# A change to a kernel

A Trainium2 kernel in raw Bass. Each change is traced through the code before it is run; then its result is given, and at the end why.

## The inputs

From the reference program:

~~~python
D_MODEL = 1024
BATCH = 1
SEQ = 256
DEPTH = 2
GRID_W = 64
N_MIXERS = 2
NORM_EPS = 1e-6
ROPE_THETA = 10000.0
RET_HEADS = 4
RET_DK = 256
RET_DV = 512
RET_QK = RET_HEADS * RET_DK
RET_V = RET_HEADS * RET_DV
RET_CHUNK = 128
ATT_HEADS = 8
ATT_KV_HEADS = 2
ATT_HD = 128
ATT_GROUP = ATT_HEADS // ATT_KV_HEADS
ATT_Q = ATT_HEADS * ATT_HD
ATT_KV = ATT_KV_HEADS * ATT_HD
Q_BLOCK = 128
D_FF = 2816
N_EXPERTS = 8
TOP_K = 2
D_FF_EXPERT = 3584
kernel_name = 'hybrid_retention_gqa_moe_adaln_encoder'
_drawn_inputs = setup_inputs
def setup_inputs(seed: int = 0) -> dict:
    key = jax.random.key(seed)
    ks = iter(jax.random.split(key, 40))
    D = D_MODEL
    def nrm(shape, scale):
        return jax.random.normal(next(ks), shape, jnp.float32) * scale
    def gain(n):
        return 1.0 + nrm((n,), 0.02)
    a = 5.0 + jnp.arange(RET_HEADS, dtype=jnp.float32)
    base_logit = jnp.log(2.0 ** a - 1.0)
    inp = {}
    inp['x'] = nrm((BATCH, SEQ, D), 1.0)
    inp['c'] = nrm((BATCH, D), 1.0)
    inp['l0_ada_w'] = nrm((D, 6 * D), 0.5 * D ** -0.5)
    inp['l0_ada_b'] = nrm((6 * D,), 0.01)
    inp['l0_norm1_g'] = gain(D)
    inp['l0_norm2_g'] = gain(D)
    inp['l0_ret_w_in'] = nrm((D, 2 * RET_QK + 2 * RET_V), D ** -0.5)
    inp['l0_ret_decay_logit'] = base_logit[None, :] + nrm((2, RET_HEADS), 0.01)
    inp['l0_ret_gn_g'] = gain(RET_V)
    inp['l0_ret_w_out'] = nrm((RET_V, D), RET_V ** -0.5)
    inp['l0_ffn_w_gate'] = nrm((D, D_FF), D ** -0.5)
    inp['l0_ffn_w_up'] = nrm((D, D_FF), D ** -0.5)
    inp['l0_ffn_w_down'] = nrm((D_FF, D), D_FF ** -0.5)
    inp['l1_ada_w'] = nrm((D, 6 * D), 0.5 * D ** -0.5)
    inp['l1_ada_b'] = nrm((6 * D,), 0.01)
    inp['l1_norm1_g'] = gain(D)
    inp['l1_norm2_g'] = gain(D)
    inp['l1_attn_w_qkv'] = nrm((D, ATT_Q + 2 * ATT_KV), D ** -0.5)
    inp['l1_attn_q_norm_g'] = gain(ATT_HD)
    inp['l1_attn_k_norm_g'] = gain(ATT_HD)
    inp['l1_attn_w_out'] = nrm((ATT_Q, D), ATT_Q ** -0.5)
    inp['l1_moe_w_router'] = nrm((D, N_EXPERTS), D ** -0.5)
    inp['l1_moe_b_router'] = nrm((N_EXPERTS,), 0.01)
    inp['l1_moe_w_gate'] = nrm((N_EXPERTS, D, D_FF_EXPERT), D ** -0.5)
    inp['l1_moe_w_up'] = nrm((N_EXPERTS, D, D_FF_EXPERT), D ** -0.5)
    inp['l1_moe_w_down'] = nrm((N_EXPERTS, D_FF_EXPERT, D), D_FF_EXPERT ** -0.5)
    inp['final_ada_w'] = nrm((D, 2 * D), 0.5 * D ** -0.5)
    inp['final_ada_b'] = nrm((2 * D,), 0.01)
    inp['final_norm_g'] = gain(D)
    return inp
def setup_inputs(seed=0):
    import zlib
    import numpy as np
    out = dict(_drawn_inputs(seed))
    spreads = {}
    factors = {'l0_ada_b': 3.97,
     'l0_norm1_g': 5.802,
     'l0_norm2_g': 5.995,
     'l0_ret_gn_g': 6.686,
     'l1_ada_b': 4.733,
     'l1_norm1_g': 8.0,
     'l1_norm2_g': 18.632,
     'l1_attn_q_norm_g': 8.0,
     'l1_attn_k_norm_g': 8.0,
     'l1_moe_b_router': 29.209,
     'final_ada_b': 4.39,
     'final_norm_g': 7.756}
    for name, (base, spread) in spreads.items():
        noise = np.random.default_rng([zlib.crc32(name.encode()), seed]).standard_normal(out[name].shape)
        drawn = base * np.exp(spread * noise) if base else spread * noise
        out[name] = jnp.asarray(drawn.astype(out[name].dtype))
    for name, factor in factors.items():
        out[name] = (out[name] * factor).astype(out[name].dtype)
    return out
~~~

## The kernel

This version passes the check below. Parts that the changes do not touch are left out, as marked.

~~~python
from contextlib import ExitStack
import numpy as np
import concourse.bass as bass
from concourse import mybir
P = 128
D = 1024
SEQ = 256
TT = SEQ // P
KT = D // P
GRID_W = 64
RH, RDK, RDV = 4, 256, 512
RQK, RV = RH * RDK, RH * RDV
# ... lines 13 to 28 left out
RING = 6
# ... lines 30 to 35 left out
N_FF = FF // FCH
# ... lines 37 to 52 left out
AC = 512
AK = KT // 2
A_IN = 8
A_FIN = A_IN
A_L1 = A_FIN + 4
A_FF = A_L1
A_AT = A_FF + N_FF - 1
A_END = A_AT + 2
# ... lines 61 to 71 left out
def shape_constants():
# ... lines 73 to 75 left out
    c[:, C_TRI:C_TRI + P] = np.triu(np.ones((P, P)), 1)
# ... lines 77 to 81 left out
        for half in range(2):
# ... lines 83 to 98 left out
def encoder(nc, x, l0_ada_w, l0_ada_b, l0_norm2_g, l0_ret_w_in, l0_ret_decay_logit,
            l0_ret_gn_g, l0_ret_w_out, l0_ffn_w_gate, l0_ffn_w_up, l0_ffn_w_down, l1_ada_w, l1_ada_b,
            l1_norm1_g, l1_norm2_g, l1_attn_w_qkv, l1_attn_q_norm_g, l1_attn_k_norm_g, l1_attn_w_out,
            l1_moe_w_router, l1_moe_b_router, l1_moe_w_gate, l1_moe_w_up, l1_moe_w_down,
            final_ada_w, final_ada_b, final_norm_g, consts, dist, columns, out):
    ctx = ExitStack()
    with ctx:
        base = (nc.sbuf_base + 31) // 32 * 32
        top = [0]
        def at(name, shape, offset, dt=F32):
            return nc.alloc_sbuf_tensor_at(name, [P] + shape, dt, offset=base + 4 * offset)
        def sb(name, shape, dt=F32):
            o = top[0]
            n = int(np.prod(shape))
            top[0] = o + (n + 7) // 8 * 8
            return at(name, shape, o, dt)
        def sem(name):
            return ctx.enter_context(nc.semaphore(name))
        stage = sb("stage", [RING, UW])
        lo = at("lo", [RING, UW], 0, F32R)
        hi = sb("hi", [HRING, UW], F32R)
        ada_at = top[0]
# ... lines 121 to 127 stand in the diff
        vecs = at("vecs", [4, KT], mods_at)
        pm = at("pm", [4, KT], mods_at + 4 * KT)
        xr = at("xr", [TT, D], mods_at + 3 * D)
        xs = sb("xs", [TT, D])
        h_at = top[0]
        hs = sb("hs", [TT, D])
        gn = at("gn", [RV], h_at)
        g_at = top[0]
        normg = sb("normg", [D])
        ropet = at("ropet", [3, 256], g_at)
        xT1 = at("xT1", [AK, SEQ], g_at)
        rqk = [None] * RH
        cst = sb("cst", [C_N])
        cact = sb("cact", [KT])
        ssq = sb("ssq", [TT])
        root = sb("root", [TT])
        rstd = sb("rstd", [TT])
        warm = sb("warm", [8])
        declog = sb("declog", [2 * RH])
        decexp = sb("decexp", [2 * RH])
        decln = sb("decln", [2 * RH])
        gstat = sb("gstat", [8, 6])
        gmv = sb("gmv", [8, 2])
        groot = sb("groot", [8])
        grstd = sb("grstd", [8])
        comb = sb("comb", [TT, E])
        meta = sb("meta", [2 * N_TAB + 8], I32)
        R = top[0]
        KW = 256
        hT_hi = at("hT_hi", [KT, SEQ], R, F32R)
        hT_lo = at("hT_lo", [KT, SEQ], R + 8 * KW, F32R)
        squares1 = at("squares1", [TT, D], R)
        squares = at("squares", [TT, D], R + 28 * KW)
        pre_w = [at(f"pre_w{i}", [KT, 2, HALF], R + 32 * i * KW) for i in range(2)]
# ... lines 162 to 168 left out
        yT_hi = at("yT_hi", [2 * KT, SEQ], R + 16 * KW, F32R)
        yT_lo = at("yT_lo", [2 * KT, SEQ], R + 32 * KW, F32R)
# ... lines 171 to 176 stand in the diff
        faT_hi = at("faT_hi", [2, SEQ], R + 20 * KW, F32R)
        faT_lo = at("faT_lo", [2, SEQ], R + 22 * KW, F32R)
# ... lines 179 to 233 left out
        assert base + 4 * (R + 64 * KW) <= nc.sbuf_usable_end, (base + 4 * (R + 64 * KW), nc.sbuf_usable_end)
        bank = ctx.enter_context(nc.psum_tensor("bank", [P, 8, 512], F32))
# ... lines 236 to 241 stand in the diff
        iota = cst[:, C_IOTA:C_IOTA + P]
        eps = cst[:, C_EPS:C_EPS + 1]
# ... lines 244 to 259 left out
        xT_out = sem("xT_out")
        h0_hi = sem("h0_hi")
# ... lines 262 to 267 stand in the diff
        const_in = sem("const_in")
        x_in = [sem(f"x_in{t}") for t in range(TT)]
# ... lines 270 to 352 left out
        e_lo = sem("e_lo")
# ... lines 354 to 366 stand in the diff
        y_sent = sem("y_sent")
# ... lines 368 to 404 left out
        def _(sp):
            sp.sem_inc(w_used, RING)
            for i in range(2):
                sp.sem_inc(a_free[i], 1)
            sp.sem_inc(a_sum, 2)
            sp.sem_inc(a_out, 1)
            sp.sem_inc(proj_out, 3)
            sp.sem_inc(y_sent, 1)
            sp.sem_inc(scale_done, 1)
            sp.sem_inc(h_ready, TT)
            sp.sem_inc(tr_done, 4)
            sp.sem_inc(hT_hi_done, 4)
            sp.sem_inc(hT_done, 4)
            sp.sem_inc(g_tr, 1)
            def load(b, src, more=0):
                sp.wait_ge(w_used, b + more + 1)
                nk = src.shape[1]
                dst_ap = stage[:, b % RING, :].rearrange("p (k n) -> p k n", k=nk)
                for ks in (slice(0, nk // 2), slice(nk // 2, nk)):
                    sp.dma_start(dst_ap[:, ks, :], src[:, ks, :]).then_inc(w_load[b % RING], 16)
            def load_pair(b, k0, cols, more=0):
                sp.wait_ge(w_used, b + more + 1)
                dst_ap = stage[:, b % RING, :].rearrange("p (k g n) -> p k g n", k=4, g=2)
                for g, wv in enumerate((fg_v, fu_v)):
                    sp.dma_start(dst_ap[:, :, g, :], wv[:, k0:k0 + 4, cols]).then_inc(w_load[b % RING], 16)
            def load_ada(c, half, w, bias, col, more=0):
                sp.wait_ge(a_free[half], c + 1 + more)
                sp.dma_start(ada_w[:, half], rows(w)[:, AK * half:AK * half + AK, bass.ds(col, AC)]).then_inc(a_load[half], 16)
                if half == 0:
                    sp.dma_start(ada_b[0:1, :], bias.unsqueeze(0)[:, bass.ds(col, AC)]).then_inc(a_load[half], 16)
# ... lines 435 to 450 left out
            sp.sem_inc(w_load[0], 16)
# ... lines 452 to 459 left out
            for u in range(4, 2 * N_IN):
                load_in(u)
                for a in ((u - 6,) if 6 <= u < 8 else (u - 8,) if 10 <= u else ()):
                    load_ada(a // 2, a % 2, l0_ada_w, l0_ada_b, 2 * D + (a // 2) * AC)
# ... lines 464 to 466 left out
            def load_fin(i):
                load_ada(A_FIN + i // 2, i % 2, final_ada_w, final_ada_b, (i // 2) * AC)
# ... lines 469 to 525 left out
            for half in range(2):
                load_ada(A_AT, half, l1_ada_w, l1_ada_b, (A_AT - A_L1) * AC)
            chunks(0, 0, 1, 4)
            load_ada(A_AT + 1, 0, l1_ada_w, l1_ada_b, (A_AT + 1 - A_L1) * AC)
            chunks(0, 0, 4, 5)
            load_ada(A_AT + 1, 1, l1_ada_w, l1_ada_b, (A_AT + 1 - A_L1) * AC)
# ... lines 532 to 544 left out
        def _(pool):
# ... lines 546 to 555 left out
            def rotate(x1, x2, co, si, shape, tmp, last):
# ... lines 557 to 561 left out
                nc.gpsimd.tensor_tensor(x1, ta, tb, ALU.subtract)
# ... lines 563 to 619 left out
            pool.wait_ge(y_zero, 32)
            with pool.Fori(1, passes) as w:
# ... lines 622 to 628 stand in the diff
                pool.wait_ge(g_tr, w)
                pool.wait_ge(snext_done, w * 2 - 1)
                pool.sem_inc(grow_free, 1)
# ... lines 632 to 636 left out
                pool.sem_inc(y_go, 1)
# ... lines 638 to 643 left out
                pool.sem_inc(y_sent, 1)
                nc.gpsimd.tensor_copy(sidx[:, 0:1], snext[:, 0:1]).then_inc(sidx_done, 1)
            pool.wait_ge(g_tr, passes)
            pool.sem_inc(grow_free, 1)
            pool.wait_ge(scale_done, 5)
            m = pool.value_load(meta[0:1, 2 * N_TAB + 1:2 * N_TAB + 2], min_val=0, max_val=3) * UNITS_ITEM
            for t in range(TT):
                for r, dst_ap in enumerate((moe[:, t, :], ysec[t][:, :])):
                    pool.wait_ge(w_used, m + (RING + U_END - 36 + 6 * (2 * t + r)))
                    pool.sem_inc(y_go, 1)
                    pool.dma_start(dst_ap, yv[r, :, t, :]).then_inc(y_in, 16)
# ... lines 655 to 659 left out
        def _(act):
# ... lines 661 to 665 left out
            def high(b, more=0, occ=0):
                act.wait_ge(w_load[b % RING], 32 * (b // RING + 1) + occ * 32)
                if b not in (U_FF + 1, U_QKV + 1):
                    act.wait_ge(w_used, RING + b - HRING + 1 + more)
                nc.scalar.copy(hi_of(b), stage[:, b % RING, :]).then_inc(hi_done, 1)
# ... lines 671 to 676 stand in the diff
                if s != 3 and tiles[0] == 0:
                    nc.scalar.activation(warm[:, s:s + 1], eps, ACT.Sqrt)
                for t in tiles:
                    if after[t]:
                        act.wait_ge(resid, after[t])
                    nc.scalar.activation((squares1 if s == 1 else squares)[:, t, :], xs[:, t, :], ACT.Square,
                                         accum_out=ssq[:, t:t + 1]).then_inc(s_link, 1)
                n_link[0] += len(tiles)
                for i, t in enumerate(tiles):
                    act.wait_ge(s_link, n_link[0] - len(tiles) + 1 + i)
                    nc.scalar.activation(root[:, t:t + 1], ssq[:, t:t + 1], ACT.Sqrt, scale=1.0 / D, bias=eps).then_inc(root_done, 1)
            def high_T(s, tiles=(0, 1)):
                for i in range(2 * tiles[0], 2 * tiles[-1] + 2):
                    act.wait_ge(tr_done, 4 * s + i + 1)
                    t, g = i // 2, i % 2
                    nc.scalar.copy(hT_hi[:, 4 * g:4 * g + 4, t * P:(t + 1) * P],
# ... lines 693 to 697 left out
            for t in range(TT):
                act.wait_ge(x_in[t], 16)
                nc.scalar.activation(bank[:, 5:7, :].rearrange("p b n -> p (b n)"), xs[:, t, :], ACT.Square,
                                     accum_out=ssq[:, t:t + 1]).then_inc(s_link, 1)
                n_link[0] += 1
                act.wait_ge(s_link, n_link[0])
                nc.scalar.activation(root[:, t:t + 1], ssq[:, t:t + 1], ACT.Sqrt, scale=1.0 / D, bias=eps).then_inc(root_done, 1)
            for t in range(TT):
                act.wait_ge(p_rstd, t + 1)
                nc.scalar.activation(xr[:, t, :], xs[:, t, :], ACT.Copy, scale=rstd[:, t:t + 1]).then_inc(xr_done, 1)
            act.wait_ge(xr_tr, 1)
            for n, b in enumerate((5, 6, 3, 7)):
                nc.scalar.copy((xT0, xT1)[n // 2][:, 2 * (n % 2):2 * (n % 2) + 2, :],
# ... lines 711 to 719 left out
            def take_chunk(cc):
                act.wait_ge(w_used, RING + U_RET + in_ends(cc) + 1)
                for t in range(TT):
                    src = bank[:, PAIRS[cc % 3][t], :]
                    if cc < 8:
                        ins = nc.scalar.copy(proj[:, cc, t, :], src)
# ... lines 726 to 728 left out
            def q_take(h):
# ... lines 730 to 732 left out
                nc.scalar.copy(rqk[h][:, 0], bank[:, 4 if h else 7, :].rearrange("p (k n) -> p k n", k=2)).then_inc(qT_done, 1)
            def k_take(h):
                act.wait_ge(qk_tr, 2 * h + 2)
                nc.scalar.copy(rqk[h][:, 1], bank[:, 5 if h else 0, :].rearrange("p (k n) -> p k n", k=2)).then_inc(kT_done, 1)
# ... lines 737 to 740 left out
            nc.scalar.copy(hi[:, 0, 0:UW // 2], stage[:, 0, 0:UW // 2]).then_inc(hi_half, 1)
            act.wait_ge(w_load[0], 32)
            nc.scalar.copy(hi[:, 0, UW // 2:UW], stage[:, 0, UW // 2:UW]).then_inc(hi_done, 1)
# ... lines 744 to 747 left out
            for u in range(4, 2 * N_IN + 1):
# ... lines 749 to 754 left out
                if u >= 14 and u % 2 == 0:
                    c = (u - 12) // 2
                    ada_take(c, mod_at(2 * D + c * AC))
# ... lines 758 to 775 left out
            def y_take(h):
                act.wait_ge(y_done, 2 * h + 2)
                act.wait_ge(st_done, 2 * h + 2)
                for t in range(TT):
                    nc.scalar.copy(proj[:, 4 + h, t, :], bank[:, (7, 2)[t], :]).then_inc(yraw_done, 1)
            def y_high(h):
                for t in range(TT):
                    act.wait_ge(y_tr, 2 * h + t + 1)
                    nc.scalar.copy(yT_hi[:, 4 * h:4 * h + 4, t * P:(t + 1) * P],
                                   bank[:, 4 + t, :].rearrange("p (k n) -> p k n", k=4)).then_inc(yT_hi_done, 1)
            ada_take(A_IN - 1, mod_at(2 * D + (A_IN - 1) * AC))
# ... lines 787 to 806 left out
            def fin_take(a):
                if a:
                    act.wait_ge(row_out, 16 * a)
# ... lines 810 to 821 stand in the diff
                cols = slice(n * CB, (n + 1) * CB)
                link(nc.scalar.activation(halfsq[:, :], xs[:, t, cols], ACT.Square, accum_out=gstat[:, t, n:n + 1]))
            nc.scalar.activation(warm[:, 1:2], eps, ACT.Sqrt)
            for t in range(TT):
# ... lines 826 to 828 left out
                nc.scalar.activation(root[:, t:t + 1], gstat[:, t, 1:2], ACT.Sqrt, scale=1.0 / D,
                                     bias=gstat[:, 4 + t, 0:1]).then_inc(root_done, 1)
                high_T(1, (t,))
            def f_silu_step(cc):
                act.wait_ge(w_used, RING + U_FF + 2 if isinstance(cc, int) and cc == 0 else cc * 3 + (RING + U_FF + 1))
                act.wait_ge(f_act, cc)
                nc.scalar.activation(fsil[:, :, :], bank[:, 0:2, 0:FCH], ACT.Silu).then_inc(f_silu, 1)
            def f_high_act(cc, dst=faT_hi):
                act.wait_ge(f_tr, cc + 1)
                nc.scalar.copy(dst[:, :, :], bank[:, 2, :].rearrange("p (k n) -> p k n", k=2)).then_inc(f_hi, 1)
            def f_chunk(it, q, pair):
# ... lines 840 to 845 stand in the diff
                    ada_take(A_FF + q - 2, mod_at(it * (2 * AC) + (q - 2) * AC), it * 2)
# ... lines 847 to 858 stand in the diff
            high(U_QKV + 1)
            ada_take(A_AT - 2, mod_at((A_AT - 2 - A_L1) * AC))
# ... lines 861 to 869 left out
            def aq_take(i):
                act.wait_ge(aq_tr, i + 1)
                dst_ap = akT[:, :, :] if i == 0 else aqT[:, 2 * i - 2:2 * i, :]
                nc.scalar.copy(dst_ap, bank[:, AQ_BANK[i], :].rearrange("p (k n) -> p k n", k=2)).then_inc(aq_out, 1)
# ... lines 874 to 882 left out
            def pT_take(h):
# ... lines 884 to 886 left out
                nc.scalar.copy(probT[:, h % 2], bank[:, 6, :].rearrange("p (k n) -> p k n", k=2)).then_inc(at_pT, 1)
            def o_take(h):
                act.wait_ge(at_o, h + 1)
                nc.scalar.copy(oT_hi[:, h, :], bank[:, O_BANK[h], 0:SEQ]).then_inc(o_hi, 1)
            def high_o(k):
                b = U_AOUT + k
                act.wait_ge(w_load[b % RING], 32 * (b // RING + 1))
                nc.scalar.copy(hi_o(k), stage[:, b % RING, :]).then_inc(hi_done, 1)
            def qkv_copy(i):
                n = QKV_ORDER[i]
                act.wait_ge(w_used, RING + U_QKV + 2 * i + 2)
                for t in range(TT):
                    nc.scalar.copy(qkv[:, t, n * CB:(n + 1) * CB], bank[:, QKV_BANK[i][t], :]).then_inc(qkv_out, 1)
# ... lines 900 to 922 left out
            ada_take(A_AT - 1, mod_at((A_AT - 1 - A_L1) * AC))
# ... lines 924 to 929 left out
            for h in range(AH):
# ... lines 931 to 939 left out
                if h == 4:
                    act.wait_ge(r_in, 32)
                    nc.scalar.copy(wr_hl[:, :, 0:E], wr[:, :, :]).then_inc(r_w, 1)
# ... lines 943 to 946 left out
            def copy_rows(t):
                act.wait_ge(h_ready, 2 * 3 + t + 1)
                act.dma_start(h_dram[t * P:(t + 1) * P, :], hs[:, t, :]).then_inc(hrow_out, 16)
                nc.scalar.copy(hh[:, t, :], hs[:, t, :]).then_inc(hh_done, 1)
            def high_e(b, more=0, occ=0):
                act.wait_ge(w_load[b % RING], 32 * (b // RING + 1) + occ * 32)
                nc.scalar.copy(hi_e(b), stage[:, b % RING, :]).then_inc(hi_done, 1)
# ... lines 954 to 969 left out
            def take_gathered(w):
                act.wait_ge(gath, w * 2 + 1)
                nc.scalar.copy(hg_hi[:, :, :], bank[:, 6:8, :].rearrange("p b (k n) -> p (b k) n", k=4)).then_inc(hg_hi_done, 1)
            def take_rows(w):
                act.wait_ge(g_tr, w + 1)
                act.wait_ge(w_used, w * UNITS_ITEM + (RING + U_MOE - 4))
                nc.scalar.copy(hg_hi[:, :, :], bank[:, 6:8, :].rearrange("p b (k n) -> p (b k) n", k=4)).then_inc(hg_hi_done, 1)
            def take_index(w, first=False):
                act.wait_ge(put_tr, w + 1)
                if first:
                    nc.scalar.copy(ix[:, 0:24], bank[:, 3, 0:24]).then_inc(put_done, 1)
                else:
                    act.wait_ge(gidx_done, w)
                    act.wait_ge(snext_done, w * 2)
                    nc.scalar.copy(ix[:, 0:9], bank[:, 3, 0:9]).then_inc(put_done, 1)
# ... lines 985 to 988 left out
            def e_high_act(n, dst=eaT_hi):
                act.wait_ge(e_tr, n + 1)
                nc.scalar.copy(dst[:, :, :], bank[:, 2, :].rearrange("p (k n) -> p k n", k=4)).then_inc(e_hi, 1)
            def take_down(n):
                act.wait_ge(dn_w, n + 1)
                cols = slice(n * CB, (n + 1) * CB)
                nc.scalar.copy(dn_hi[:, cols], dnw[n][:, :]).then_inc(dn_hi_done, 1)
            def take_out(w, used):
                act.wait_ge(w_used, used)
                act.wait_ge(y_sent, w)
                nc.scalar.copy(yout[:, :], bank[:, 4:6, :].rearrange("p b n -> p (b n)")).then_inc(dn_out, 1)
# ... lines 1000 to 1021 left out
            for j in range(2, N_EC - 1):
                chunk(U_MOE - 2 + 6 * j, j, 0, 0)
                if j > 3:
                    ada_take(A_AT + j - 4, mod_at((A_AT + j - 4 - A_L1) * AC))
# ... lines 1026 to 1055 left out
            nc.scalar.copy(ix[:, 30:31], bank[:, 3, SEQ:SEQ + 1])
            nc.scalar.copy(put[:, 0:SEQ], bank[:, 3, 0:SEQ]).then_inc(put_done, 1)
# ... lines 1058 to 1068 left out
        def _(dve):
# ... lines 1070 to 1073 left out
                dve.wait_ge(v_link, n_link[0])
            def low(b, more=0):
# ... lines 1076 to 1082 stand in the diff
                acc = ada_acc[:, c % 2, :]
                for j in range(AK):
                    k = AK * half + j
                    ins = nc.vector.scalar_tensor_tensor(out=acc, in0=ada_w[:, half, j, :], scalar=cact[:, k:k + 1],
                                                         in1=acc if k else ada_b[:, :], op0=ALU.mult, op1=ALU.add)
                    if k < KT - 1:
                        ins.then_inc(a_step, 1)
                        dve.wait_ge(a_step, (KT - 1) * c + k + 1 + more * (KT - 1))
# ... lines 1091 to 1096 stand in the diff
                dve.wait_ge(g_in, 16 * s)
                if took:
                    dve.wait_ge(a_out, 1 + took)
                nc.vector.scalar_tensor_tensor(out=m[:, 1, :], in0=m[:, 1, :], scalar=1.0, in1=normg[:, :],
                                               op0=ALU.add, op1=ALU.mult).then_inc(scale_done, 1)
            def norm(s, after=(0, 0)):
# ... lines 1103 to 1111 left out
                for t in range(TT):
# ... lines 1113 to 1115 left out
                    link(nc.vector.reciprocal(rstd[:, t:t + 1], root[:, t:t + 1]))
                    nc.vector.scalar_tensor_tensor(out=hs[:, t, :], in0=hs[:, t, :], scalar=rstd[:, t:t + 1],
                                                   in1=m[:, 0, :], op0=ALU.mult, op1=ALU.add).then_inc(h_ready, 1)
            def low_T(s, tiles=(0, 1)):
                for i in range(2 * tiles[0], 2 * tiles[-1] + 2):
                    dve.wait_ge(hT_hi_done, 4 * s + i + 1)
                    t, g = i // 2, i % 2
                    nc.vector.tensor_tensor(hT_lo[:, 4 * g:4 * g + 4, t * P:(t + 1) * P],
                                            bank[:, 4 + i, :].rearrange("p (k n) -> p k n", k=4),
                                            hT_hi[:, 4 * g:4 * g + 4, t * P:(t + 1) * P].bitcast(F32),
                                            ALU.subtract).then_inc(hT_done, 1)
            def residual(s, order, used):
                m = mods[:, s % 2, 2]
                for (n, t, src), u in zip(order, used):
                    cols = slice(n * CB, (n + 1) * CB)
                    if u is None:
# ... lines 1132 to 1136 left out
            def pre(half, ks):
                acc = pre_sum(half)
                for k in ks:
                    dve.wait_ge(pre_load[half * KT + k], 16)
                    if k == 0:
                        ins = nc.vector.tensor_scalar(acc, pre_w[half][:, k], cact[:, k:k + 1], None, ALU.mult)
                    else:
                        ins = nc.vector.scalar_tensor_tensor(out=acc, in0=pre_w[half][:, k], scalar=cact[:, k:k + 1],
                                                             in1=acc, op0=ALU.mult, op1=ALU.add)
# ... lines 1146 to 1162 left out
            def low_pre(half, k):
                j = AK * half + k
                dve.wait_ge(h0_hi, j + 1)
                nc.vector.tensor_tensor(hT_lo[:, j, :], yT[:, k, :], hT_hi[:, j, :].bitcast(F32),
                                        ALU.subtract).then_inc(h0_done, 1)
            dve.wait_ge(c_act, 1)
            pre(0, range(0, 1))
            for t in range(TT):
                dve.wait_ge(root_done, t + 1)
                ins = nc.vector.reciprocal(rstd[:, t:t + 1], root[:, t:t + 1])
# ... lines 1173 to 1175 left out
            nc.vector.tensor_tensor(lo[:, 0, 0:UW // 2], stage[:, 0, 0:UW // 2], hi[:, 0, 0:UW // 2].bitcast(F32), ALU.subtract)
            dve.wait_ge(hi_done, 1)
            nc.vector.tensor_tensor(lo[:, 0, UW // 2:UW], stage[:, 0, UW // 2:UW], hi[:, 0, UW // 2:UW].bitcast(F32),
                                    ALU.subtract).then_inc(lo_done, 1)
# ... lines 1180 to 1203 left out
            for u in range(6, 2 * N_IN):
                low(U_RET + u)
                if u < 8:
                    ada(0, u - 6)
# ... lines 1208 to 1212 left out
                elif u < 7 + 2 * A_IN:
                    ada((u - 7) // 2, (u - 7) % 2)
            def fin(i):
                ada(A_FIN + i // 2, i % 2)
# ... lines 1217 to 1233 left out
            def gate(i):
# ... lines 1235 to 1238 left out
                link(nc.vector.tensor_scalar(y, y, gmv[:, i, 0:1], grstd[:, i:i + 1], ALU.subtract, ALU.mult))
                nc.vector.tensor_tensor(g, y, g, ALU.mult).then_inc(gated, 1)
            def low_y(i):
# ... lines 1242 to 1244 left out
                nc.vector.tensor_tensor(yT_lo[:, 4 * h:4 * h + 4, t * P:(t + 1) * P],
                                        bank[:, 4 + t, :].rearrange("p (k n) -> p k n", k=4),
                                        yT_hi[:, 4 * h:4 * h + 4, t * P:(t + 1) * P].bitcast(F32),
                                        ALU.subtract).then_inc(yT_done, 1)
# ... lines 1249 to 1274 left out
            low(U_ROUT + 3)
            fin(2)
# ... lines 1277 to 1289 stand in the diff
                link(nc.vector.tensor_tensor(hs[:, t, cols], src, mods[:, s % 2, 2, cols], ALU.mult))
            def seam_add(t, n):
# ... lines 1292 to 1296 left out
            def seam_shift(s, t):
                dve.wait_ge(root_done, 2 * s + t + 1)
                link(nc.vector.reciprocal(rstd[:, t:t + 1], root[:, t:t + 1]))
                for n in range(2):
                    cols = slice(n * CB, (n + 1) * CB)
                    nc.vector.scalar_tensor_tensor(out=hs[:, t, cols], in0=hs[:, t, cols], scalar=rstd[:, t:t + 1],
# ... lines 1303 to 1329 left out
            def f_low_act(cc, dst=faT_lo, part=faT_hi):
                dve.wait_ge(f_hi, cc + 1)
                nc.vector.tensor_tensor(dst[:, :, :], bank[:, 2, :].rearrange("p (k n) -> p k n", k=2),
                                        part[:, :, :].bitcast(F32), ALU.subtract).then_inc(f_lo, 1)
            def f_units(it, q, between=None):
                b = U_FF + 2 + 3 * q
                cc = it * 2 + 1 + q
                low(b, it * 6)
                f_mul(cc - 1)
                if between is not None:
                    between()
                low(b + 1, it * 6)
                f_low_act(cc - 1)
# ... lines 1343 to 1352 stand in the diff
            with dve.Fori(1, last) as it:
                for q in range(2):
                    f_units(it, q)
                    ada_slot(it, q)
            f_units(last, 0)
            ada_slot(last, 0)
            scale(2, A_L1 + 4)
# ... lines 1360 to 1365 stand in the diff
            low(U_QKV + 1)
            def seam_scale(s, t, after):
# ... lines 1368 to 1386 left out
            def ada_step(c, k):
# ... lines 1388 to 1390 left out
                if k == 0:
                    dve.wait_ge(a_sum, c + 1)
                acc = ada_acc[:, c % 2, :]
                ins = nc.vector.scalar_tensor_tensor(out=acc, in0=ada_w[:, half, k % AK, :], scalar=cact[:, k:k + 1],
                                                     in1=acc if k else ada_b[:, :], op0=ALU.mult, op1=ALU.add)
# ... lines 1396 to 1398 left out
                else:
                    ins.then_inc(a_acc, 1)
                    dve.wait_ge(a_acc, c + 1)
                if k % AK == AK - 1:
                    dve.sem_inc(a_free[half], 1)
# ... lines 1404 to 1408 left out
            def head_rope(first, m, tab, ready):
# ... lines 1410 to 1420 left out
                nc.vector.tensor_tensor(x[:, :, :, 0, :], c[:, :, :, 0, :], sn[:, :, :, 1, :], ALU.subtract)
# ... lines 1422 to 1428 left out
            def low_o(k):
                b = U_AOUT + k
                dve.wait_ge(hi_done, b + 1)
                nc.vector.tensor_tensor(lo[:, b % RING, :], stage[:, b % RING, :], hi_o(k).bitcast(F32),
                                        ALU.subtract).then_inc(lo_done, 1)
            low(U_QKV + 2)
            for k in range(2):
                ada_step(A_AT - 1, k)
            low(U_QKV + 3)
            for k in range(2, 5):
                ada_step(A_AT - 1, k)
# ... lines 1440 to 1447 left out
            for k in range(5, KT):
                ada_step(A_AT - 1, k)
# ... lines 1450 to 1466 left out
            def o_low(h):
                dve.wait_ge(o_hi, h + 1)
                nc.vector.tensor_tensor(oT_lo[:, h, :], bank[:, O_BANK[h], 0:SEQ], oT_hi[:, h, :].bitcast(F32),
                                        ALU.subtract).then_inc(o_lo, 1)
# ... lines 1471 to 1495 left out
            nc.vector.tensor_tensor(wr_hl[:, :, E:2 * E], wr[:, :, :], wr_hl[:, :, 0:E].bitcast(F32), ALU.subtract).then_inc(r_w, 1)
# ... lines 1497 to 1518 left out
            def rows_low(t):
                dve.wait_ge(hh_done, t + 1)
                nc.vector.tensor_tensor(hl[:, t, :], hs[:, t, :], hh[:, t, :].bitcast(F32), ALU.subtract).then_inc(hl_done, 1)
            def low_e(b, more=0):
                dve.wait_ge(hi_done, b + 1 + more)
                nc.vector.tensor_tensor(lo[:, b % RING, :], stage[:, b % RING, :], hi_e(b).bitcast(F32),
                                        ALU.subtract).then_inc(lo_done, 1)
# ... lines 1526 to 1550 left out
            nc.vector.tensor_tensor(rsm[:, :, 4, 0:1], rsm[:, :, 1, 1:2], rsm[:, :, 1, 0:1], ALU.subtract).then_inc(r_d, 1)
# ... lines 1552 to 1573 left out
            def low_rows(w):
                dve.wait_ge(hg_hi_done, w + 1)
                nc.vector.tensor_tensor(hg_lo[:, :, :], bank[:, 6:8, :].rearrange("p b (k n) -> p (b k) n", k=4),
                                        hg_hi[:, :, :].bitcast(F32), ALU.subtract).then_inc(hg_lo_done, 1)
            def e_low_act(n, dst=eaT_lo, part=eaT_hi):
                dve.wait_ge(e_hi, n + 1)
                nc.vector.tensor_tensor(dst[:, :, :], bank[:, 2, :].rearrange("p (k n) -> p k n", k=4),
                                        part[:, :, :].bitcast(F32), ALU.subtract).then_inc(e_lo, 1)
# ... lines 1582 to 1603 left out
            def low_down(n):
                dve.wait_ge(dn_hi_done, n + 1)
                cols = slice(n * CB, (n + 1) * CB)
                nc.vector.tensor_tensor(dn_lo[:, cols], dnw[n][:, :], dn_hi[:, cols].bitcast(F32),
                                        ALU.subtract).then_inc(dn_done, 1)
# ... lines 1609 to 1643 left out
            for j in range(2, N_EC - 1):
                b, i = U_MOE - 2 + 6 * j, 4 * (j - 2)
                low_e(b)
                ada_step(A_AT + (i) // KT, (i) % KT)
                e_mul(j - 1, RING + b - 2)
                low_e(b + 1)
                ada_step(A_AT + (i + 1) // KT, (i + 1) % KT)
                low_e(b + 2)
                low_e(b + 3)
                ada_step(A_AT + (i + 2) // KT, (i + 2) % KT)
                e_low_act(j - 1)
                low_e(b + 4)
                ada_step(A_AT + (i + 3) // KT, (i + 3) % KT)
# ... lines 1657 to 1721 left out
        def _(pe):
            mm = nc.tensor.matmul
            def ada_sum(c, more=0):
# ... lines 1725 to 1730 stand in the diff
            def turn(s, tiles=(0, 1), halves=None):
                for i in range(2 * tiles[0], 2 * tiles[-1] + 2):
                    t, g = i // 2, i % 2
                    if halves is not None and g == 0:
# ... lines 1735 to 1741 left out
            def three(dst_ap, a_hi, a_lo, w_hi, w_lo, first, last):
                mm(dst_ap, a_hi, w_hi, start=first, stop=False)
                mm(dst_ap, a_hi, w_lo, start=False, stop=False)
                return mm(dst_ap, a_lo, w_hi, start=False, stop=last)
# ... lines 1746 to 1750 left out
            def product(b, more, nk, k0, lhs_hi, lhs_lo, dsts, first, last, hT_from=None, tell=False, each=None, between=None):
                h, l = unit(b, nk, more)
                for t, dst_ap in enumerate(dsts):
                    if t and between is not None:
                        between()
                    if hT_from is not None:
                        pe.wait_ge(hT_done, 4 * hT_from + 2 * t + k0 // 4 + 1)
                    for k in range(nk):
                        if t == 0 and each is not None:
                            pe.wait_ge(each, k0 + k + 1)
                        tok = slice(t * P, (t + 1) * P)
                        ins = three(dst_ap, lhs_hi[:, k0 + k, tok], lhs_lo[:, k0 + k, tok], h[:, k, :], l[:, k, :],
# ... lines 1763 to 1767 left out
            def sum_pre(half):
                pe.wait_ge(p_acc, half + 1)
                for j in range(2 * AK):
                    ins = mm(bank[:, COL_BANK[half], j:j + 1], pre_sum(half)[:, j // AK, (j % AK) * P:(j % AK + 1) * P],
                             ones[:, 0:1], start=True, stop=True)
# ... lines 1773 to 1804 left out
            for u in range(2 * N_IN):
# ... lines 1806 to 1811 left out
                if u == 8:
                    ada_sum(0)
                if u >= 11 and u % 2:
                    ada_sum((u - 9) // 2)
            def scores(h):
# ... lines 1817 to 1820 left out
                for jt in range(TT):
                    for k in range(2):
                        ins = mm(bank[:, 6, jt * SEQ:(jt + 1) * SEQ], rqk[h][:, 1, k, jt * P:(jt + 1) * P],
                                 rqk[h][:, 0, k, :], start=(k == 0), stop=(k == 1))
                ins.then_inc(sc_done, 1)
            def values(h):
# ... lines 1827 to 1830 left out
                for t in range(TT):
                    for jt in range(TT):
                        ins = mm(bank[:, (7, 2)[t], :], dec[:, h, jt * SEQ + t * P:jt * SEQ + (t + 1) * P],
# ... lines 1834 to 1880 left out
            out_unit(2)
            turn_y(3)
# ... lines 1883 to 1894 stand in the diff
                for j in range(2):
                    product(b + j, more, 4, 4 * j, hT_hi, hT_lo, [bank[:, t, :] for t in range(TT)], j == 0, j == 1, hT_from)
# ... lines 1897 to 1903 left out
            def f_down(b, more, cc, first, last, lhs=(faT_hi, faT_lo), between=None):
                pe.wait_ge(f_lo, cc + 1)
                h, l = unit(b, 2, more)
                for t in range(TT):
                    if t and between is not None:
# ... lines 1909 to 1930 left out
            f_turn(0)
# ... lines 1932 to 1942 stand in the diff
                for q in range(2):
                    f_chunk(U_FF + 2 + 3 * q, it * 6, it * 2 + 1 + q, False, A_FF + q - 1, it * 2)
# ... lines 1945 to 1951 stand in the diff
                product(U_QKV + k, 0, 4, 4 * kg, hT_hi, hT_lo, [bank[:, QKV_BANK[i][t], :] for t in range(TT)],
                        kg == 0, kg == 1)
            def qkv_half(k, t, between=None):
# ... lines 1955 to 1957 left out
                for j in range(4):
                    if j == 3 and between is not None:
# ... lines 1960 to 1972 left out
            def a_scores(h):
                if h >= 2:
                    pe.wait_ge(at_exp, 2 * h - 2)
                for t in range(TT):
                    ins = mm(bank[:, 4 + h % 2, t * SEQ:(t + 1) * SEQ], aqT[:, h, t * P:(t + 1) * P],
# ... lines 1978 to 1988 left out
            def a_values(h):
# ... lines 1990 to 1993 left out
                for k in range(TT):
                    ins = mm(bank[:, O_BANK[h], 0:SEQ], qkv[:, k, vo:vo + AHD], probT[:, h % 2, k, :],
# ... lines 1996 to 2027 left out
            ada_sum(A_AT - 1)
            qkv_half(5, 1)
            for h in range(AH):
# ... lines 2031 to 2037 left out
                if h == 1:
                    pe.wait_ge(a_out, 1 + A_AT)
# ... lines 2040 to 2075 left out
            mm(bank[:, 2, 16:24], ones, rsm[:, 1, 8, :], start=False, stop=True).then_inc(r_rank, 1)
# ... lines 2077 to 2133 left out
            def scatter():
                pe.wait_ge(put_done, extra + (E + 1))
                for n in range(2):
                    pe.wait_ge(dn_done, n + 1)
                    cols = slice(n * CB, (n + 1) * CB)
                    for t in range(TT):
                        mm(bank[:, (6, 4)[t] + n, :], put[:, t * P:(t + 1) * P], dn_hi[:, cols], start=True, stop=False)
                        mm(bank[:, (6, 4)[t] + n, :], put[:, t * P:(t + 1) * P], dn_lo[:, cols], start=False, stop=True).then_inc(scat, 1)
# ... lines 2142 to 2196 left out
            pe.wait_ge(a_out, 1 + A_END)
# ... lines 2198 to 2246 left out
~~~

## The check

Each version is built for the chip and then run in the instruction-level simulator with its race detector on. The run must end, and the outputs must be finite and agree with the reference within bounds. A version can fail by a data race, a semaphore race, a deadlock, NaN or inf, wrong values, a read of memory that it has not written, or a refusal by the build. The simulator fills memory that was never written with NaN and refuses most reads of bytes that still belong to an earlier tile.

## Change 1, to the kernel above

~~~diff
--- before.py
+++ after.py
@@ -121,7 +121,9 @@
         ada_w = sb("ada_w", [2, AK, AC])
         xT0 = at("xT0", [AK, SEQ], ada_at)
         ada_b = sb("ada_b", [AC])
+        acc_at = top[0]
         ada_acc = sb("ada_acc", [2, AC])
+        ada_lo = at("ada_lo", [2, AC], acc_at, F32R)
         m_at = top[0]
         mods_at = top[0]
         mods = sb("mods", [2, 3, D])
@@ -171,6 +173,9 @@
         yT = at("yT", [AK, SEQ], R + 28 * KW)
         finrow = at("finrow", [AC], R + 62 * KW)
         hi_f = at("hi_f", [UW], R + 48 * KW, F32R)
+        fin_hi = at("fin_hi", [AC], R + 58 * KW, F32R)
+        ones_r = at("ones_r", [P], R + 60 * KW, F32R)
+        ada_hi = at("ada_hi", [2, AC], R + 44 * KW, F32R)
         halfsq = at("halfsq", [CB], R + 56 * KW)
         fsil = at("fsil", [TT, FCH], R + 16 * KW)
         fact = at("fact", [TT, FCH], R + 18 * KW)
@@ -236,6 +241,8 @@
         fin_dram = nc.dram_tensor("fin_rows", [1, 2 * D], F32, kind="Internal").ap()
         h_dram = nc.dram_tensor("h_rows", [SEQ, D], F32, kind="Internal").ap()
         y_dram = nc.dram_tensor("y_rows", [2 * SEQ, D], F32, kind="Internal").ap()
+        def high_sum(c):
+            return fin_hi[:, :] if c < A_FF else ada_hi[:, c % 2, :]
         ident = cst[:, C_ID:C_ID + P]
         ones = cst[:, C_ONE:C_ONE + P]
         tri = cst[:, C_TRI:C_TRI + P]
@@ -262,6 +269,8 @@
         h0_done = sem("h0_done")
         table_in = sem("table_in")
         a_acc = sem("a_acc")
+        a_hi = sem("a_hi")
+        a_lo = sem("a_lo")
         a_step = sem("a_step")
         a_sum = sem("a_sum")
         a_out = sem("a_out")
@@ -354,13 +363,11 @@
         dn_hi_done = sem("dn_hi_done")
         dn_done = sem("dn_done")
         scat = sem("scat")
-        moe_add = sem("moe_add")
         stored = sem("stored")
         hrow_out = sem("hrow_out")
         gidx_done = sem("gidx_done")
         grow_in = sem("grow_in")
         g_tr = sem("g_tr")
-        put_seen = sem("put_seen")
         grow_free = sem("grow_free")
         y_zero = sem("y_zero")
         y_out = sem("y_out")
@@ -622,7 +629,6 @@
                 e = pool.value_load(meta[0:1, bass.ds(w, 1)], min_val=0, max_val=E - 1)
                 pool.wait_ge(put_done, w)
                 pool.wait_ge(sidx_done, w)
-                pool.sem_inc(put_seen, 1)
                 nc.gpsimd.tensor_copy(snext[:, 0:1], ix[:, bass.ds(e, 1)]).then_inc(snext_done, 1)
                 nc.gpsimd.tensor_copy(gidx[:, 0:1], ix[:, 8:9]).then_inc(gidx_done, 1)
                 pool.wait_ge(gidx_done, w)
@@ -671,6 +677,9 @@
             def ada_take(c, dst_ap, more=0):
                 act.wait_ge(a_sum, 2 + c + 1 + more)
                 nc.scalar.copy(dst_ap, bank[:, 3, :]).then_inc(a_out, 1)
+            def ada_high(i, dst_ap, acc, more=0):
+                act.wait_ge(a_acc, A_FIN + i + 1 + more)
+                nc.scalar.copy(dst_ap, acc).then_inc(a_hi, 1)
             def mod_at(col):
                 return mods[:, :, :, :].rearrange("p a b d -> p (a b d)")[:, bass.ds(col, AC)]
             def norm(s, after=(0, 0), tiles=(0, 1)):
@@ -810,12 +819,18 @@
                 ada_take(A_FIN + a, finrow[:, :])
                 act.wait_ge(a_out, 1 + A_FIN + a + 1)
                 act.dma_start(fin_dram[0:1, a * AC:(a + 1) * AC], finrow[0:1, :]).then_inc(row_out, 16)
+            def fin_high(i):
+                ada_high(i, high_sum(A_FIN + i), ada_acc[:, (A_FIN + i) % 2, :])
+            nc.scalar.copy(ones_r[:, :], ones)
+            fin_high(0)
             high(U_ROUT + 6)
+            fin_take(0)
+            fin_high(1)
             high(U_ROUT + 7)
-            fin_take(0)
             high(U_FF)
+            fin_take(1)
+            fin_high(2)
             high(U_FF + 1)
-            fin_take(1)
             fin_take(2)
             def half_square(t, n):
                 act.wait_ge(resid, 1 + 2 * t + n)
@@ -840,6 +855,9 @@
                 b = U_FF + 2 + 3 * q
                 cc = it * 2 + 1 + q
                 high(b, it * 6, it)
+                if pair:
+                    c = A_FF + q - 2
+                    ada_high(c - A_FIN, high_sum(c), ada_acc[:, c % 2, :], it * 2)
                 f_silu_step(cc - 1)
                 high(b + 1, it * 6, it)
                 if pair:
@@ -847,12 +865,14 @@
                 f_high_act(cc - 1)
                 high(b + 2, it * 6, it)
             f_chunk(0, 0, False)
+            fin_high(3)
             fin_take(3)
             f_chunk(0, 1, False)
             with act.Fori(1, (N_FF - 1) // 2) as it:
                 f_chunk(it, 0, True)
                 f_chunk(it, 1, True)
             high(U_QKV - 1)
+            ada_high(A_AT - 2 - A_FIN, high_sum(A_AT - 2), ada_acc[:, (A_AT - 2) % 2, :])
             f_silu_step(N_FF - 1)
             high(U_QKV)
             f_high_act(N_FF - 1, faT2_hi)
@@ -1076,7 +1096,11 @@
                 dve.wait_ge(hi_done, b + 1 + more)
                 nc.vector.tensor_tensor(lo[:, b % RING, :], stage[:, b % RING, :],
                                         hi_of(b).bitcast(F32), ALU.subtract).then_inc(lo_done, 1)
-            def ada(c, half, more=0):
+            def ada_low(c, more=0):
+                dve.wait_ge(a_hi, c - A_FIN + 1 + more)
+                nc.vector.tensor_tensor(ada_lo[:, c % 2, :], ada_acc[:, c % 2, :], high_sum(c).bitcast(F32),
+                                        ALU.subtract).then_inc(a_lo, 1)
+            def ada(c, half, more=0, split=None):
                 dve.wait_ge(a_load[half], (32, 16)[half] * (c + 1) + more * (32, 16)[half])
                 if half == 0:
                     dve.wait_ge(a_sum, c + 1 + more)
@@ -1091,6 +1115,8 @@
                     else:
                         ins.then_inc(a_acc, 1)
                         dve.wait_ge(a_acc, c + 1 + more)
+                    if split is not None and j == 1:
+                        ada_low(split, more)
                 dve.sem_inc(a_free[half], 1)
             def scale(s, took):
                 m = mods[:, s % 2]
@@ -1277,13 +1303,16 @@
             low(U_ROUT + 4)
             low_y(6)
             low_y(7)
+            ada_low(A_FIN)
             fin(3)
             low(U_ROUT + 5)
+            ada_low(A_FIN + 1)
             fin(4)
             low(U_ROUT + 6)
             fin(5)
             low(U_ROUT + 7)
             low(U_FF)
+            ada_low(A_FIN + 2)
             low(U_FF + 1)
             def seam_gate(s, t, n, src):
                 cols = slice(n * CB, (n + 1) * CB)
@@ -1343,10 +1372,10 @@
                 low(b + 2, it * 6)
             def ada_slot(it, q):
                 ada(A_FF + q - 1, 1, it * 2)
-                ada(A_FF + q, 0, it * 2)
+                ada(A_FF + q, 0, it * 2, A_FF + q - 1)
             f_units(0, 0, between=lambda: fin(6))
             fin(7)
-            ada(A_FF, 0)
+            ada(A_FF, 0, 0, A_FIN + 3)
             f_units(0, 1)
             ada_slot(0, 1)
             last = (N_FF - 1) // 2 - 1
@@ -1360,6 +1389,7 @@
             f_units(last, 1)
             ada(A_AT - 2, 1)
             low(U_QKV - 1)
+            ada_low(A_AT - 2)
             f_mul(N_FF - 1)
             low(U_QKV)
             f_low_act(N_FF - 1, faT2_lo, faT2_hi)
@@ -1725,6 +1755,11 @@
                 pe.wait_ge(a_acc, c + 1 + more)
                 pe.wait_ge(a_out, c + 1 + more)
                 mm(bank[:, 3, :], ones, ada_acc[:, c % 2, :], start=True, stop=True).then_inc(a_sum, 1)
+            def ada_split_sum(c, more=0):
+                pe.wait_ge(a_lo, c - A_FIN + 1 + more)
+                pe.wait_ge(a_out, c + 1 + more)
+                mm(bank[:, 3, :], ones_r[:, :], high_sum(c), start=True, stop=False)
+                mm(bank[:, 3, :], ones_r[:, :], ada_lo[:, c % 2, :], start=False, stop=True).then_inc(a_sum, 1)
             def keep_busy(n, b):
                 for _ in range(n):
                     mm(bank[:, b, 0:P], ones, ident, start=True, stop=True)
@@ -1883,12 +1918,12 @@
             pe.wait_ge(st_done, 2 * RH)
             pe.wait_ge(yraw_done, 2 * RH)
             out_unit(3)
-            ada_sum(A_FIN)
+            ada_split_sum(A_FIN)
             out_unit(4)
             out_unit(5)
-            ada_sum(A_FIN + 1)
+            ada_split_sum(A_FIN + 1)
             out_unit(6)
-            ada_sum(A_FIN + 2)
+            ada_split_sum(A_FIN + 2)
             out_unit(7)
             def f_gate_up(b, more, cc, hT_from=None):
                 pe.wait_ge(f_act, cc)
@@ -1932,11 +1967,11 @@
             def f_chunk(b, more, cc, first, c, a=0):
                 f_gate_up(b, more, cc)
                 f_down(b + 2, more, cc - 1, first, False)
-                ada_sum(c, a)
+                ada_split_sum(c, a)
                 f_turn(cc)
             f_gate_up(U_FF + 2, 0, 1)
-            ada_sum(A_FIN + 3)
             f_down(U_FF + 4, 0, 0, True, False)
+            ada_split_sum(A_FIN + 3)
             f_turn(1)
             f_chunk(U_FF + 5, 0, 2, False, A_FF)
             with pe.Fori(1, (N_FF - 1) // 2 - 1) as it:
@@ -1945,7 +1980,7 @@
             f_chunk(U_QKV - 7, 0, N_FF - 2, False, A_AT - 3)
             f_gate_up(U_QKV - 4, 0, N_FF - 1)
             f_down(U_QKV - 2, 0, N_FF - 2, False, False, between=lambda: f_turn(N_FF - 1))
-            ada_sum(A_AT - 2)
+            ada_split_sum(A_AT - 2)
             f_down(U_QKV - 1, 0, N_FF - 1, False, True, lhs=(faT2_hi, faT2_lo))
             def qkv_unit(k):
                 i, kg = k // 2, k % 2
~~~

### Trace

1. The hunks, in order.
- `ada_lo`, F32R, is laid over `ada_acc` at `acc_at`.
- `fin_hi` (58..60 KW above R), `ones_r` (60..60.5 KW) and `ada_hi` (44..48 KW) are added.
- `high_sum(c)` picks `fin_hi` when `c < A_FF`, otherwise `ada_hi[:, c % 2]`.
- Semaphores `a_hi`, `a_lo` come in; `moe_add`, `put_seen` and one `pool.sem_inc(put_seen, 1)` go out.
- ACT: `ada_high`, `fin_high`, the `ones_r` copy, reordered `fin_take`, `ada_high` in `f_chunk` and before `f_silu_step(N_FF - 1)`.
- DVE: `ada_low`, the `split` argument of `ada`, and calls of both.
- PE: `ada_split_sum`, two F32R matmuls into bank 3, replaces `ada_sum` for chunks `A_FIN` to `A_AT - 2`; the sum of `A_FIN + 3` moves after `f_down`.

2. Constants. `A_FIN` is 8, `A_FF` is 12, `N_FF` is 2816/256 = 11 (FCH of 256 agrees with `faT_hi` of two 128-blocks), so `A_AT` is 22 and `A_END` 24. The ACT loop `Fori(1, 5)` runs trips 1 to 4 and the PE loop `Fori(1, 4)` trips 1 to 3. With an exclusive end, ACT's chunks run 12 to 19, then 20 follows outside; PE's run 13 to 18, then 19 and 20. The counts fit.

3. Operands. `ada_lo` and both highs are F32R, written by `tensor_tensor` and `copy`, as the other hi/lo pairs are. The moving operand is 512 columns and bank 3 is 512 fp32, one bank, which is the limit the Trainium skill gives for a matmul output on its PSUM page. `start=True` then `start=False` is one group on bank 3, with no other matmul between the two on PE's queue. The DVE write of `ada_lo` over `ada_acc` has identical start, shape and element size, so each element replaces itself.

4. Is `ones_r` finished before PE reads it? ACT issues `nc.scalar.copy(ones_r[:, :], ones)` with no increment, then `fin_high(0)` increments `a_hi`. DVE waits `a_hi`, writes `ada_lo`, increments `a_lo`, and PE waits `a_lo`. ScalarE's queue is strict FIFO per the Trainium skill's PSUM page, which speaks of the queue; completion of the earlier copy is not separately waited for. The printed passing code has the same form at `ix[:, 30:31]`, which is only precedent. This stays a minor doubt, not a finding.

5. The final chunks 8 to 11. ACT `fin_high(0)` waits `a_acc` >= 9 and writes `fin_hi`; DVE `ada_low(A_FIN)` waits `a_hi` >= 1; PE waits `a_lo` >= 1 and `a_out` >= 9. `fin_take(0)` waits `a_sum` >= 11, after both matmuls, and precedes `fin_high(1)`. So `fin_hi` is not overwritten early. Likewise `fin_take(1)` precedes `fin_high(2)`, `fin_take(2)` precedes `fin_high(3)`, and `fin_take(3)` precedes the loop. Hi, low and sum all call `high_sum` with 8..11, so all use `fin_hi`. This closes.

6. Can these waits deadlock? DVE's `ada_low(A_FIN + 1)` needs `fin_high(1)`, which needs `fin_take(0)`, which needs PE's sum after `out_unit(3)`; DVE has already issued `low(U_ROUT + 5)`, and `a_lo` 1 came before `fin(3)`. `ada_low(A_FIN + 2)` stands after `low(U_FF)` and its ACT partner after `high(U_FF)`, so no cycle. In the loop, DVE at (1,0) waits for `a_hi` of chunk 13, which ACT posts at (1,1) after `high(b)`. That `high` needs an older unit used; PE can consume the units of (1,0) before its sum of 13, because their lows precede `ada_slot(1, 0)`. No cycle appears, apart from the size of `HRING`, which is left out.

7. Does the loop pick the same buffer on all three engines? `high_sum` is a Python test on the static index, while the trip enters only through `more`. ACT: `c = A_FF + q - 2`, so c is 10 or 11 and `high_sum(c)` is `fin_hi` on every trip. Thus real chunks 12, 13, ..., 19 all go to `fin_hi`.
- The accumulator parity is still right, because `more` is even: real 12 uses index 10 % 2 = 0, real 13 uses 1.
- DVE: `ada_slot` passes `split = A_FF + q - 1`. For q = 0 this is 11, `fin_hi`; for q = 1 it is 12, `ada_hi[:, 0]`.
- PE: chunk 12 by `f_chunk(..., A_FF)`, `ada_hi[:, 0]`; in the loop q = 0 gives 11, `fin_hi`, and q = 1 gives 12, `ada_hi[:, 0]`.
The names disagree with ACT's for the even chunks.

8. Even chunks 12, 14, 16, 18. ACT's high lies in `fin_hi`, DVE computes `ada_acc - ada_hi[0]`, and PE adds `ada_hi[0]` and that difference. No printed line has written `ada_hi[0]` so far. Its bytes, 44..46 KW, lie inside `yT_lo` (32..48 KW), which `low_y(0)` to `low_y(7)` fill completely, unless a left-out buffer rewrote them since. Whatever finite value X is there, X + (acc - X) gives acc again, but the difference is now rounded as a whole to F32R. These chunks lose the split's accuracy but keep their value roughly. This is not yet decisive.

9. Odd chunks 13, 15, 17: ACT, DVE and PE all use `fin_hi`. ACT's next write of `fin_hi` follows `ada_take` of the same chunk, which waits for PE's sum. For chunk 13, `a_hi` >= 11 - 8 + 1 + 2 = 6 is exactly six highs. These are right.

10. Chunk 19, the last of the loop. ACT trip 4, q = 1: c = 11, `more` = 8, real 19, written to `fin_hi`. DVE `ada_slot(last, 0)` with last = 4: split = 11, more = 8, `a_hi` >= 12, low = acc - `fin_hi`, a small residue. PE is outside its loop: `f_chunk(U_QKV - 7, 0, N_FF - 2, False, A_AT - 3)` passes c = 19 statically, so `high_sum(19)` is `ada_hi[:, 1]`. No printed call writes `ada_hi[:, 1]`: ACT's only `ada_hi` write is chunk 20, parity 0. PE therefore sums stale bytes at 46..48 KW plus a residue; here DVE and PE used different highs, so nothing cancels. The high part of chunk 19 is lost.

11. Where does it go? `ada_take` puts real chunk 19 at column (19 - 12) * 512 = 3584, which is `mods[1, 0, 512:]`, the second half of the shift of the norm before the MoE. That shift's drawn scale is several tenths; it becomes the ones-sum of stale `yT_lo` rows. It enters every token's `hs` for 512 columns, then the router and experts, where changed logits can switch some tokens' top-2.

12. Would it show differently? The stale bytes were written, by `yT_lo`, so they are finite and not unwritten NaN. The tensors are placed by explicit offset as overlapping views throughout, so a stale-owner refusal has no printed support. PE's read is ordered after the DVE writes, since PE had to consume `yT_lo` in the out units. Chunk 20 uses `ada_hi[0]` on all engines, and ACT writes it after `ada_take` of 18 and 19. No race follows from this.

13. The removed semaphores: the printed lines show no wait on `put_seen` or `moe_add`; left-out lines cannot be judged. The new pair keeps the count equal.

14. Weighing. Chunk 19's mismatch occurs on every schedule and yields finite wrong modulation. The even chunks' loss of precision comes earlier but is small. The `ones_r` ordering is a lesser doubt. The forecast is an orderly run that ends with outputs out of bounds.

Verdict before the run: it gives wrong values (chance of passing: 4 in 100).

### Result

The version read memory that it had not written, or went out of bounds.

~~~text
RuntimeError: Attempt to read data for sbuf tensor ada_hi_101 (id: 58) accessed memory that's potentially conflicting with
  - yT_lo_95 (line 109, 
~~~

## Trying a fix

Step 7 found the fault: the message, cut after `line 109`, names `ada_hi_101` as read and `yT_lo_95` as owner of its bytes, as step 8 places chunk 12. The repair must let all engines choose from `c + more`; mending `high_sum` also covers chunk 19.

~~~diff
--- before.py
+++ after.py
@@ -242,6 +242,6 @@
         h_dram = nc.dram_tensor("h_rows", [SEQ, D], F32, kind="Internal").ap()
         y_dram = nc.dram_tensor("y_rows", [2 * SEQ, D], F32, kind="Internal").ap()
-        def high_sum(c):
-            return fin_hi[:, :] if c < A_FF else ada_hi[:, c % 2, :]
+        def high_sum(c, more=0):
+            return fin_hi[:, :] if isinstance(more, int) and c + more < A_FF else ada_hi[:, c % 2, :]
         ident = cst[:, C_ID:C_ID + P]
         ones = cst[:, C_ONE:C_ONE + P]
@@ -858,5 +858,5 @@
                 if pair:
                     c = A_FF + q - 2
-                    ada_high(c - A_FIN, high_sum(c), ada_acc[:, c % 2, :], it * 2)
+                    ada_high(c - A_FIN, high_sum(c, it * 2), ada_acc[:, c % 2, :], it * 2)
                 f_silu_step(cc - 1)
                 high(b + 1, it * 6, it)
@@ -1099,5 +1099,5 @@
             def ada_low(c, more=0):
                 dve.wait_ge(a_hi, c - A_FIN + 1 + more)
-                nc.vector.tensor_tensor(ada_lo[:, c % 2, :], ada_acc[:, c % 2, :], high_sum(c).bitcast(F32),
+                nc.vector.tensor_tensor(ada_lo[:, c % 2, :], ada_acc[:, c % 2, :], high_sum(c, more).bitcast(F32),
                                         ALU.subtract).then_inc(a_lo, 1)
             def ada(c, half, more=0, split=None):
@@ -1759,5 +1759,5 @@
                 pe.wait_ge(a_lo, c - A_FIN + 1 + more)
                 pe.wait_ge(a_out, c + 1 + more)
-                mm(bank[:, 3, :], ones_r[:, :], high_sum(c), start=True, stop=False)
+                mm(bank[:, 3, :], ones_r[:, :], high_sum(c, more), start=True, stop=False)
                 mm(bank[:, 3, :], ones_r[:, :], ada_lo[:, c % 2, :], start=False, stop=True).then_inc(a_sum, 1)
             def keep_busy(n, b):
~~~

Chunks 8 to 11 keep `fin_hi`; a loop's `more` is no Python int, so chunks 12 to 20 use `ada_hi` by parity on ACT, DVE and PE, and `more` is even. Each take precedes the next high, so reuse stays ordered. Counts and space are unchanged. The risks are a left-out buffer alive in 44 to 48 KW during the feed-forward loop, and the uncounted `ones_r` copy; neither is supported by the message, so a pass is likely. Chance of passing: 82 in 100.

The patched version failed with a data race.

~~~text
RaceCondition: Single-core race (core 0)
WRITE(again_120) without proper synchronization with prior op READ(ada_hi_101) which is PE instruction #1715, but this WRITE is only synchronized with PE instructions through #1666. The current op is SDMA packets on SWDGE queue 0 (qPoolDynamic) engines 0,1,2,3,4,5,6,7,8,9,10,11,12,13,14,15 (#5 on engine 0).
Prior Instruction I-5613 :  PE Matmult wait:S[a_out]>=20 out=[dt.float32@bank_set+1536:[[4096, 128], [1, 512]]] in=[dt.float32r@ada_hi_101_set+512:[[1024, 128], [1, 512]], dt.float32r@ones_r_100_set:[[128, 128], [1, 128]]] start_tensor_calc=True stop_tensor_calc=False tile_size=(128, 128) tile_position=(0, 0) 
[cut]
~~~

### A second try, on top of the first

The first fault is gone: every engine now picks the same buffer, and another fault that it hid shows. The message, cut after `tile_position`, reports a `qPoolDynamic` DMA writing `again_120`, synchronized with PE only through #1666. The prior read is PE #1715; its wait `a_out` >= 20 and its offset +512 make it chunk 19's high sum from `ada_hi[:, 1]`, 46 to 48 KW. The line of the change at fault is the placing of `ada_hi` at `R + 44 * KW`. The lines of `again` are left out; likely it is an early load for attention. One repair is to supply bytes idle until chunk 20 is summed. `hs` offers them: the transposes before `f_gate_up` end its reads, and `seam_gate` likely rewrites it only after the last `f_down`. Delaying the DMA would need a left-out line.

~~~diff
--- before.py
+++ after.py
@@ -176,5 +176,5 @@
         fin_hi = at("fin_hi", [AC], R + 58 * KW, F32R)
         ones_r = at("ones_r", [P], R + 60 * KW, F32R)
-        ada_hi = at("ada_hi", [2, AC], R + 44 * KW, F32R)
+        ada_hi = at("ada_hi", [2, AC], h_at, F32R)
         halfsq = at("halfsq", [CB], R + 56 * KW)
         fsil = at("fsil", [TT, FCH], R + 16 * KW)
~~~

`ada_hi` takes 1024 of the 2048 words of `hs`, so no space is added, and `again` no longer meets it. Chunk 12 is the first written there, after `hs` has been transposed; chunk 20 is summed before the last down product, from which `seam_gate` takes its source. The risks are a left-out line that uses `hs` inside the feed-forward loop, and a further race of the left-out DMAs with `fin_hi` or `ones_r`. Chance of passing: 70 in 100.

The patched version passed the check.

The run confirms that `ada_hi` over `hs` meets no reported race or stale read; the patched version was not run on a chip. Both patches together cure the faults and keep the whole split, with no wait added. The second rests on left-out lines for the DMA into `again` and the uses of `hs`. It gives up `hs` as free space during chunks 12 to 20. Another place to mend is the Pool DMA's wait, in left-out lines.

## Why change 1 failed

The first failure is decided by the check's rule that most reads of bytes still belonging to an earlier tile are refused. The message names no instruction. DVE's `ada_low` for chunk 12 is the likely reader, because PE waits for `a_lo`.

The second fault falls under the race rule: a DMA's write must be ordered after the last read of its bytes, and queues do not order one another. PE's order is carried to Pool only by counts that Pool waits for, directly or through another engine. Those reached an earlier PE instruction than the sum of chunk 19.

Before the change neither rule was touched here: `ada_sum` multiplied `ones` by `ada_acc` itself, so no high buffer was chosen, and these sums read nothing at 44 to 48 KW.

A chip would be harmed by the first fault: for chunk 19 DVE subtracts `fin_hi`, while PE adds the unrelated `ada_hi[:, 1]` (not run).

The trace in hindsight. Steps 7 and 8 reached the first cause: "No printed line has written `ada_hi[0]` so far", with its bytes inside `yT_lo`. Step 12 then lost the result: "a stale-owner refusal has no printed support". That assumed explicitly placed views share ownership, yet `yT_lo` and `ada_hi` are separate `at` tensors, and the check states its rule on bytes of an earlier tile. Step 12's "finite and not unwritten NaN" answered only half of that rule.

Step 8's "not yet decisive" is false for the same reason: the run stops before the wrong values of steps 10 and 11. Step 14's "orderly run" falls with it. The arithmetic for chunk 19 holds, and the patched version lacks that fault: trip 4 writes `ada_hi[:, 1]` and PE's static 19 reads it.

Step 12's "No race follows from this" looked at `yT_lo` and at the reuse of `ada_hi`, not at the next owner of the bytes. The lines of `again`, whose bytes meet 46 to 48 KW, are left out, so the printed code could not clear the placement. Nor need those bytes still be `yT_lo`'s when chunk 19 is summed, as steps 11 and 12 took for granted: the DMA into `again` may already have landed. Neither patch touches the `ones_r` copy of step 4, and the patched version passed with it.

To carry over. When a helper picks a buffer from a static index while the loop trip travels in a separate offset, evaluate it for each engine's own call. If the reader's name has no earlier write and its bytes were last written through another tensor, forecast the stale-tile refusal, which the check gives for most such reads, before wrong values. For a buffer placed by offset, check the next owner of its bytes as well as the last one.
